# Two-layer encoder: SwiGLU, pooling, gated convolution, neighbourhood attention, layer norm

A Trainium2 kernel in Tile, and a series of changes to it. Each change is traced through the code, then its result is given.

The kernel keeps 256 tokens in two `xs` tiles of 128 partitions and runs three parts per layer: a feed-forward, the mixers and a second feed-forward, each closed by a layer norm. Every weight unit is loaded by SP and split by ACT and DVE into a high and a low float32r tile, and PE sums three products per operand pair into PSUM. The `Pacer` holds an estimated clock: `step` advances it, emits hooks that have come due and loads at most one further weight unit, while `need` forces the hooks of one tag. Four `ps_acc` banks carry attention scores and the accumulators `acc[t][n]`, and four `ps_mm` banks carry the other products and transposes. `tc.manual_schedule` names all five engines, so each follows the order in which the code emits its instructions, and tile dependencies and slot releases order the engines against each other.

## The reference

~~~python
import math
import jax, jax.numpy as jnp
from jax import lax
import numpy as np
D_MODEL = 1024
BATCH = 1
SEQ = 256
DEPTH = 2
D_FF = 2816
D_POOL = 256
POOL_WINDOWS = (2, 4, 8, 16)
POOL_GROUP = D_POOL // len(POOL_WINDOWS)
D_CONV = 256
CONV_WIDTH = 3
NA_HEADS = 8
NA_HEAD_DIM = 64
D_NA = NA_HEADS * NA_HEAD_DIM
D_MIX = D_POOL + D_CONV + D_NA
GRID_W = 64
NA_ROWS = 8
NA_COLS = 16
D_IN = D_POOL + 3 * D_CONV + 3 * D_NA
ALPHA = (2.0 * DEPTH) ** 0.25
BETA = (8.0 * DEPTH) ** -0.25
LN_EPS = 1e-5
NEG_INF = -1e30
kernel_name = "hybrid_pool_conv_natten_encoder"
def layer_norm(x, g, b):
    xf = x.astype(jnp.float32)
    mu = jnp.mean(xf, axis=-1, keepdims=True)
    var = jnp.mean(jnp.square(xf - mu), axis=-1, keepdims=True)
    y = (xf - mu) * lax.rsqrt(var + LN_EPS)
    return (y * g.astype(jnp.float32) + b.astype(jnp.float32)).astype(x.dtype)
def swiglu(x, w_gate, w_up, w_down):
    return (jax.nn.silu(x @ w_gate) * (x @ w_up)) @ w_down
def pool_mixer(u, pool_w, pool_scale):
    bsz, s, _ = u.shape
    ng = len(POOL_WINDOWS)
    uf = u.astype(jnp.float32).reshape(bsz, s, ng, POOL_GROUP)
    cs = jnp.concatenate([jnp.zeros((bsz, 1, ng, POOL_GROUP), jnp.float32),
                          jnp.cumsum(uf, axis=1)], axis=1)
    t = jnp.arange(s)
    outs = []
    for g, w in enumerate(POOL_WINDOWS):
        lo = jnp.clip(t - w // 2, 0, s)
        hi = jnp.clip(t - w // 2 + w, 0, s)
        cnt = (hi - lo).astype(jnp.float32)[None, :, None]
        mean = (cs[:, hi, g] - cs[:, lo, g]) / cnt
        outs.append(mean - uf[:, :, g])
    p = jnp.stack(outs, axis=2).astype(u.dtype)
    y = jnp.einsum('bsgc,gcd->bsgd', p, pool_w) * pool_scale.reshape(ng, POOL_GROUP)
    return y.reshape(bsz, s, D_POOL)
def gated_conv_mixer(gate_b, gate_c, h, conv_w):
    z = gate_c * h
    zp = jnp.pad(z, ((0, 0), (1, 1), (0, 0)))
    y = conv_w[0] * zp[:, :-2] + conv_w[1] * zp[:, 1:-1] + conv_w[2] * zp[:, 2:]
    return gate_b * y
def neighbourhood_attention(q, k, v, rpb):
    bsz, s, _ = q.shape
    rows = s // GRID_W
    kr = min(NA_ROWS, rows)
    shp = (bsz, rows, GRID_W, NA_HEADS, NA_HEAD_DIM)
    q, k, v = q.reshape(shp), k.reshape(shp), v.reshape(shp)
    r = jnp.arange(rows)
    row_start = jnp.clip(r - kr // 2, 0, rows - kr)
    row_idx = row_start[:, None] + jnp.arange(kr)[None, :]
    kb = k[:, row_idx]
    vb = v[:, row_idx]
    c = jnp.arange(GRID_W)
    col_start = jnp.clip(c - NA_COLS // 2, 0, GRID_W - NA_COLS)
    col_valid = (c[None, :] >= col_start[:, None]) & (c[None, :] < col_start[:, None] + NA_COLS)
    dr = row_idx - r[:, None] + (NA_ROWS - 1)
    dc = jnp.clip(c[None, :] - c[:, None], -(NA_COLS - 1), NA_COLS - 1) + (NA_COLS - 1)
    bias = rpb[:, dr[:, None, :, None], dc[None, :, None, :]]
    scores = jnp.einsum('brqhd,brikhd->bhrqik', q, kb).astype(jnp.float32) * (NA_HEAD_DIM ** -0.5)
    scores = scores + bias.astype(jnp.float32)
    scores = jnp.where(col_valid[:, None, :], scores, NEG_INF)
    p = jax.nn.softmax(scores, axis=(-2, -1)).astype(v.dtype)
    o = jnp.einsum('bhrqik,brikhd->brqhd', p, vb)
    return o.reshape(bsz, s, D_NA)
def setup_inputs(seed: int = 0) -> dict:
    key = jax.random.key(seed)
    ks = jax.random.split(key, 16)
    L, D, F = DEPTH, D_MODEL, D_FF
    nrm = lambda k, shp: jax.random.normal(k, shp, jnp.float32)
    x = nrm(ks[0], (BATCH, SEQ, D))
    ffn1_w_gate = nrm(ks[1], (L, D, F)) * D ** -0.5
    ffn1_w_up = nrm(ks[2], (L, D, F)) * D ** -0.5
    ffn1_w_down = nrm(ks[3], (L, F, D)) * (BETA * F ** -0.5)
    ffn2_w_gate = nrm(ks[4], (L, D, F)) * D ** -0.5
    ffn2_w_up = nrm(ks[5], (L, D, F)) * D ** -0.5
    ffn2_w_down = nrm(ks[6], (L, F, D)) * (BETA * F ** -0.5)
    col_scale = jnp.concatenate([
        jnp.ones((D_POOL + 2 * D_CONV,), jnp.float32),
        jnp.full((D_CONV,), BETA, jnp.float32),
        jnp.ones((2 * D_NA,), jnp.float32),
        jnp.full((D_NA,), BETA, jnp.float32)])
    w_in = nrm(ks[7], (L, D, D_IN)) * D ** -0.5 * col_scale
    pool_w = nrm(ks[8], (L, len(POOL_WINDOWS), POOL_GROUP, POOL_GROUP)) * POOL_GROUP ** -0.5
    pool_scale = 1.0 + 0.1 * nrm(ks[9], (L, D_POOL))
    conv_w = nrm(ks[10], (L, CONV_WIDTH, D_CONV)) * CONV_WIDTH ** -0.5
    rpb = 0.02 * nrm(ks[11], (L, NA_HEADS, 2 * NA_ROWS - 1, 2 * NA_COLS - 1))
    w_out = nrm(ks[12], (L, D_MIX, D)) * (BETA * D_MIX ** -0.5)
    ln_g = 1.0 + 0.05 * nrm(ks[13], (L, 3, D))
    ln_b = 0.02 * nrm(ks[14], (L, 3, D))
    return {"x": x,
            "ffn1_w_gate": ffn1_w_gate, "ffn1_w_up": ffn1_w_up, "ffn1_w_down": ffn1_w_down,
            "ffn2_w_gate": ffn2_w_gate, "ffn2_w_up": ffn2_w_up, "ffn2_w_down": ffn2_w_down,
            "w_in": w_in, "pool_w": pool_w, "pool_scale": pool_scale, "conv_w": conv_w,
            "rpb": rpb, "w_out": w_out, "ln_g": ln_g, "ln_b": ln_b}
def reference(x, ffn1_w_gate, ffn1_w_up, ffn1_w_down, ffn2_w_gate, ffn2_w_up, ffn2_w_down,
              w_in, pool_w, pool_scale, conv_w, rpb, w_out, ln_g, ln_b):
    splits = np.cumsum([D_POOL, D_CONV, D_CONV, D_CONV, D_NA, D_NA])
    for l in range(DEPTH):
        x = layer_norm(ALPHA * x + 0.5 * swiglu(x, ffn1_w_gate[l], ffn1_w_up[l], ffn1_w_down[l]),
                       ln_g[l, 0], ln_b[l, 0])
        proj = x @ w_in[l]
        u, gb, gc, h, q, k, v = jnp.split(proj, splits, axis=-1)
        y_a = pool_mixer(u, pool_w[l], pool_scale[l])
        y_b = gated_conv_mixer(gb, gc, h, conv_w[l])
        y_c = neighbourhood_attention(q, k, v, rpb[l])
        y = jnp.concatenate([y_a, y_b, y_c], axis=-1) @ w_out[l]
        x = layer_norm(ALPHA * x + y, ln_g[l, 1], ln_b[l, 1])
        x = layer_norm(ALPHA * x + 0.5 * swiglu(x, ffn2_w_gate[l], ffn2_w_up[l], ffn2_w_down[l]),
                       ln_g[l, 2], ln_b[l, 2])
    return x
_drawn_inputs = setup_inputs
def setup_inputs(seed=0):
    import zlib
    import numpy as np
    out = dict(_drawn_inputs(seed))
    spreads = {}
    factors = {'pool_scale': 2.667, 'rpb': 64.0}
    for name, (base, spread) in spreads.items():
        noise = np.random.default_rng([zlib.crc32(name.encode()), seed]).standard_normal(out[name].shape)
        drawn = base * np.exp(spread * noise) if base else spread * noise
        out[name] = __import__('jax').numpy.asarray(drawn.astype(out[name].dtype))
    for name, factor in factors.items():
        out[name] = (out[name] * factor).astype(out[name].dtype)
    return out
~~~

## The kernel

This version passes the check below.

~~~python
import math
from contextlib import ExitStack
import concourse.bass as bass
import concourse.tile as tile
from concourse import mybir
from concourse.masks import make_identity
from concourse._compat import with_exitstack
F32 = mybir.dt.float32
F32R = mybir.dt.float32r
AF = mybir.ActivationFunctionType
ALU = mybir.AluOpType
AX = mybir.AxisListType
PSUM = bass.MemoryType.PSUM
P = 128
SEQ = 256
NT = SEQ // P
D = 1024
KC = D // P
DFF = 2816
DEPTH = 2
HEADS = 8
HD = 64
GRID = 64
ROWS = SEQ // GRID
NA_COLS = 16
WINDOWS = (2, 4, 8, 16)
PADL = 8
ALPHA = (2.0 * DEPTH) ** 0.25
EPS = 1e-5
NEG = -1e30
QB = GRID // 2
KW = QB + NA_COLS // 2
KOFF = GRID - KW
WIN = KW + NA_COLS // 2
TABW = WIN + QB - 1
TAB0 = QB - NA_COLS // 2
W_SLOTS = 24
RAW_SLOTS = 4
PZ = 4
ORDER = (0, 1, 4, 5, 6, 7, 2, 3)
_BACC = {"dynamic_dma_scratch_size": 1024}
X1_AT = 4
X1_TR = 3
LN_TR = (4.5, 7.2)
GB_AT = 14.0
H_TR = 4.1
U_TR = 2.6
POOL_AT = 16.0
A_S = 1.5
A_STEP = 0.8
A_NORM = 2.6
A_TR = 1.2
A_PV = 1.4
MM512 = 0.218
MM256 = 0.1095
class Pacer:
    def __init__(self, units, load):
        self.clock = 0.0
        self.hooks = []
        self.count = 0
        self.plan = units
        self.load = load
        self.next = 0
        self.live = {}
        self.limit = W_SLOTS // 2
        self.stop = len(units)
    def at(self, delay, tag, fn):
        self.hooks.append((self.clock + delay, self.count, tag, fn))
        self.count += 1
    def run(self, due):
        while True:
            found = sorted((h for h in self.hooks if due(h)), key=lambda h: (h[0], h[1]))
            if not found:
                return
            self.hooks.remove(found[0])
            found[0][3]()
    def step(self, us):
        self.clock += us
        self.run(lambda h: h[0] <= self.clock)
        self.pump(1)
    def need(self, tag):
        self.run(lambda h: h[2] == tag)
    def emit(self):
        key, src, shape = self.plan[self.next]
        self.next += 1
        self.live[key] = self.load(src, shape)
    def pump(self, most):
        while most and self.next < self.stop and len(self.live) < self.limit:
            self.emit()
            most -= 1
    def get(self, key):
        while key not in self.live:
            assert len(self.live) < self.limit, (key, list(self.live))
            self.emit()
        return self.live[key]
    def free(self, key):
        del self.live[key]
@with_exitstack
def encoder_kernel(
    ctx: ExitStack,
    tc: tile.TileContext,
    x, f1g, f1u, f1d, f2g, f2u, f2d,
    w_in, pool_w, pool_scale, conv_w, rpb, w_out, ln_g, ln_b,
    out,
):
    nc = tc.nc
    PE, ACT, DVE, POOL, SP = nc.tensor, nc.scalar, nc.vector, nc.gpsimd, nc.sync
    cp = ctx.enter_context(tc.tile_pool(name="cp", bufs=1))
    rawp = ctx.enter_context(tc.tile_pool(name="rawp", bufs=RAW_SLOTS))
    wp = ctx.enter_context(tc.tile_pool(name="wp", bufs=W_SLOTS))
    hp = ctx.enter_context(tc.tile_pool(name="hp", bufs=6))
    xp = ctx.enter_context(tc.tile_pool(name="xp", bufs=1))
    tp = ctx.enter_context(tc.tile_pool(name="tp", bufs=5))
    ap_ = ctx.enter_context(tc.tile_pool(name="ap", bufs=6))
    bp = ctx.enter_context(tc.tile_pool(name="bp", bufs=1))
    sp = ctx.enter_context(tc.tile_pool(name="sp", bufs=4))
    ps_acc = ctx.enter_context(tc.tile_pool(name="ps_acc", bufs=4, space=PSUM))
    ps_mm = ctx.enter_context(tc.tile_pool(name="ps_mm", bufs=4, space=PSUM))
    ctx.enter_context(tc.manual_schedule(engines={PE.engine, ACT.engine, DVE.engine, POOL.engine, SP.engine}))
    counter = [0]
    def nm(s):
        counter[0] += 1
        return f"{s}_{counter[0]}"
    def f32(t):
        return t.bitcast(F32)
    def dram(ap, offset, dims):
        return bass.AP(tensor=ap.tensor, offset=ap.offset + offset, ap=dims)
    def mirrored(v):
        dims = [list(d) for d in v.ap]
        step, n = dims[-1]
        dims[-1] = [-step, n]
        return bass.AP(tensor=v.tensor, offset=v.offset + (n - 1) * step, ap=dims)
    def halves(n):
        return [slice(i * n // 2, (i + 1) * n // 2) for i in range(2)]
    def bank(tag="mm"):
        pool = ps_mm if tag == "mm" else ps_acc
        return pool.tile([P, 512], F32, tag=tag, name=nm(tag))
    def unit_tiles(shape):
        raw = rawp.tile([P, 1024], F32, tag="raw", name=nm("raw"))
        hi = wp.tile([P, 1024], F32R, tag="w", name=nm("whi"))
        lo = wp.tile([P, 1024], F32R, tag="w", name=nm("wlo"))
        return [t.rearrange("p (a b) -> p a b", a=shape[0]) for t in (raw, hi, lo)]
    def split(raw, hi, lo):
        ACT.copy(hi, raw)
        DVE.tensor_tensor(lo, raw, f32(hi), ALU.subtract)
    def load(src, shape):
        raw, hi, lo = unit_tiles(shape)
        SP.dma_start(raw, src)
        split(raw, hi, lo)
        return hi, lo
    def col_units(key, w, c0, cols):
        k = 1024 // cols
        return [
            (
                (*key, i),
                w[i * k * P : (i + 1) * k * P, c0 : c0 + cols].rearrange("(k p) c -> p k c", p=P),
                (k, cols),
            )
            for i in range(KC // k)
        ]
    def row_unit(key, w, f):
        return [((*key, f), w[f * P : (f + 1) * P, :].rearrange("p (a b) -> p a b", a=2), (2, 512))]
    NCH = DFF // P
    NPAIR = NCH // 2
    TAIL = 3
    def behind(p):
        return [q for q in ([0, 1] if p == 2 else [p - 1]) if q < NPAIR - TAIL]
    def ffn_plan(key, wg, wu, wd):
        units = col_units((*key, "g", 0), wg, 0, 512) + col_units((*key, "u", 0), wu, 0, 512)
        for p in range(2, NPAIR):
            units += col_units((*key, "g", p), wg, p * 256, 256)
            units += col_units((*key, "u", p), wu, p * 256, 256)
            for q in behind(p):
                units += row_unit((*key, "d"), wd, 2 * q) + row_unit((*key, "d"), wd, 2 * q + 1)
        for f in range(2 * (NPAIR - TAIL), NCH):
            units += row_unit((*key, "d"), wd, f)
        return units
    PROJ = {"q0": 1024, "k0": 1536, "q1": 1280, "k1": 1792, "gc": 512, "h": 768}
    def mixer_plan(key, wi, wo):
        units = col_units((*key, "v"), wi, 2048, 512) + col_units((*key, "ug"), wi, 0, 512)
        for name, c0 in PROJ.items():
            units += col_units((*key, name), wi, c0, 256)
        for c in ORDER:
            units += row_unit((*key, "o"), wo, c)
        return units
    units, starts = [], [0]
    for l in range(DEPTH):
        for part in (
            ffn_plan((l, 0), f1g[l], f1u[l], f1d[l]),
            mixer_plan((l, 1), w_in[l], w_out[l]),
            ffn_plan((l, 2), f2g[l], f2u[l], f2d[l]),
        ):
            units += part
            starts.append(len(units))
    pc = Pacer(units, load)
    xs = [xp.tile([P, D], F32, tag=f"x{t}", name=nm("x")) for t in range(NT)]
    def load_x(t, h):
        SP.dma_start(xs[t][:, halves(D)[h]], x[0, t * P : (t + 1) * P, halves(D)[h]])
    key0, src0, shape0 = units[0]
    first = unit_tiles(shape0)
    for h in range(2):
        load_x(0, h)
        SP.dma_start(first[0][:, h], src0[:, h])
    ident = cp.tile([P, P], F32, tag="ident", name="ident")
    make_identity(nc, ident)
    half_t = cp.tile([P, 1], F32, tag="half", name="half_t")
    POOL.memset(half_t, -0.5)
    def new_xT():
        hi = xp.tile([P, KC, SEQ], F32R, tag="xhi", name=nm("xhi"))
        lo = xp.tile([P, KC, SEQ], F32R, tag="xlo", name=nm("xlo"))
        return hi, lo
    def transpose_x(t, half, xT):
        ts = slice(t * P, (t + 1) * P)
        tr = bank().rearrange("p (a b) -> p a b", a=4)
        for j in range(4):
            kc = half * 4 + j
            PE.transpose(tr[:, j, :], xs[t][:, kc * P : (kc + 1) * P], ident)
        ks = slice(half * 4, half * 4 + 4)
        ACT.copy(xT[0][:, ks, ts], tr)
        DVE.tensor_tensor(xT[1][:, ks, ts], tr, f32(xT[0][:, ks, ts]), ALU.subtract)
    def x_stat(ps, key, cols, t, xT, free):
        k = 1024 // cols
        ts = slice(t * P, (t + 1) * P)
        for i in range(KC // k):
            x_stat_unit(ps, key, i, cols, ts, xT)
            if free:
                pc.free((*key, i))
            if i < KC // k - 1:
                pc.step(3 * k * MM512)
    def x_stat_unit(ps, key, i, cols, ts, xT):
        k = 1024 // cols
        hi, lo = pc.get((*key, i))
        for j in range(k):
            kc = i * k + j
            PE.matmul(ps, xT[0][:, kc, ts], hi[:, j, :], start=(kc == 0), stop=False)
            PE.matmul(ps, xT[1][:, kc, ts], hi[:, j, :], start=False, stop=False)
            PE.matmul(ps, xT[0][:, kc, ts], lo[:, j, :], start=False, stop=(kc == KC - 1))
    def w_stat(ps, key, xT):
        for ft in range(2):
            c = slice(ft * P, (ft + 1) * P)
            for i in range(2):
                hi, lo = pc.get((*key, i))
                for j in range(4):
                    kc = i * 4 + j
                    o = ps[:, ft * SEQ : (ft + 1) * SEQ]
                    PE.matmul(o, hi[:, j, c], xT[0][:, kc, :], start=(kc == 0), stop=False)
                    PE.matmul(o, hi[:, j, c], xT[1][:, kc, :], start=False, stop=False)
                    PE.matmul(o, lo[:, j, c], xT[0][:, kc, :], start=False, stop=(kc == KC - 1))
                if ft == 1:
                    pc.free((*key, i))
                if ft == 0 or i == 0:
                    pc.step(12 * MM256)
    def r_stat(ps, key, act, t, n, first, last):
        hi, lo = pc.get(key)
        ts = slice(t * P, (t + 1) * P)
        PE.matmul(ps, act[0][:, ts], hi[:, n, :], start=first, stop=False)
        PE.matmul(ps, act[1][:, ts], hi[:, n, :], start=False, stop=False)
        PE.matmul(ps, act[0][:, ts], lo[:, n, :], start=False, stop=last)
    gbs = []
    def load_gb(l, i):
        g = xp.tile([P, D], F32, tag="lng", name=nm("lng"))
        b = xp.tile([P, D], F32, tag="lnb", name=nm("lnb"))
        SP.dma_start(g, dram(ln_g, (l * 3 + i) * D, [[0, P], [1, D]]))
        SP.dma_start(b, dram(ln_b, (l * 3 + i) * D, [[0, P], [1, D]]))
        gbs.append((g, b))
    hs = halves(D)
    def ln_stats(t, n, acc, stats):
        xt = xs[t][:, hs[n]]
        DVE.scalar_tensor_tensor(xt, xt, ALPHA, acc, ALU.mult, ALU.add)
        DVE.bn_stats(stats[:, n, :], xt)
    def ln_rest(t, stats, store):
        g, b = gbs[-1]
        xt = xs[t]
        mv = sp.tile([P, 2], F32, tag="mv", name=nm("mv"))
        rs = sp.tile([P, 1], F32, tag="rs", name=nm("rs"))
        DVE.bn_aggr(mv, stats.rearrange("p a b -> p (a b)"))
        POOL.tensor_scalar(rs, mv[:, 1:2], EPS, None, ALU.add)
        POOL.tensor_tensor(rs, rs, half_t, ALU.pow)
        for h in range(2):
            DVE.scalar_tensor_tensor(xt[:, hs[h]], xt[:, hs[h]], mv[:, 0:1], g[:, hs[h]], ALU.subtract, ALU.mult)
        for c in hs:
            DVE.scalar_tensor_tensor(xt[:, c], xt[:, c], rs[:, 0:1], b[:, c], ALU.mult, ALU.add)
            if store:
                SP.dma_start(out[0, t * P : (t + 1) * P, c], xt[:, c])
    def finish(keys, act, acc, last_key, next_gb, store, stop):
        nT = None if store else new_xT()
        for t in range(NT):
            stats = sp.tile([P, 2, 6], F32, tag="stats", name=nm("stats"))
            by_half = t == 0 or store
            if not by_half:
                pc.stop = stop
            for c in keys[:2] if by_half else keys:
                for n in range(2):
                    r_stat(acc[t][n], c, act(c), t, n, False, c == last_key)
                    if t == 1 and n == 1:
                        pc.free(c)
                    pc.step(3 * MM512)
            for n in range(2):
                for c in keys[2:] if by_half else ():
                    r_stat(acc[t][n], c, act(c), t, n, False, c == last_key)
                    if t == 1 and n == 1:
                        pc.free(c)
                    if n == 0 or c != last_key:
                        pc.step(3 * MM512)
                    else:
                        pc.clock += 3 * MM512
                ln_stats(t, n, acc[t][n], stats)
            ln_rest(t, stats, store)
            pc.stop = len(units)
            if not store:
                for h in range(2):
                    pc.at(LN_TR[t] + 0.6 * h, f"x{t}", lambda t=t, h=h: transpose_x(t, h, nT))
        if next_gb:
            pc.at(GB_AT, "gb", lambda: load_gb(*next_gb))
        return nT
    def new_h():
        return hp.tile([P, 2, 2, SEQ], F32R, tag="h", name=nm("hT"))
    def silu(gate):
        sg = tp.tile([P, 512], F32, tag="t", name=nm("sg"))
        ACT.activation(sg, gate, AF.Silu)
        return sg
    def gated(up, sg):
        hf = tp.tile([P, 512], F32, tag="t", name=nm("hf"))
        DVE.scalar_tensor_tensor(hf, up, 0.5, sg, ALU.mult, ALU.mult)
        return hf
    def ffn(key, xT, next_gb, stop, store=False):
        hts = {0: new_h(), 1: new_h()}
        def gated_transposed(t, gate, up):
            hf = gated(up, gate[0])
            def tr_():
                tr = bank().rearrange("p (a b) -> p a b", a=4)
                for j in range(4):
                    PE.transpose(tr[:, j, :], hf[:, j * P : (j + 1) * P], ident)
                ts = slice(t * P, (t + 1) * P)
                for q in range(2):
                    src = tr[:, 2 * q : 2 * q + 2, :]
                    ACT.copy(hts[q][:, 0, :, ts], src)
                    DVE.tensor_tensor(hts[q][:, 1, :, ts], src, f32(hts[q][:, 0, :, ts]), ALU.subtract)
            pc.at(H_TR, "h", tr_)
        gk, uk = (*key, "g", 0), (*key, "u", 0)
        if key == (0, 0):
            for h in range(2):
                transpose_x(0, h, xT)
                split(*[f[:, h] for f in first])
            pc.live[key0] = first[1:]
            pc.next = 1
            pc.pump(X1_AT - 1)
            for h in range(2):
                load_x(1, h)
            res = []
            for k in (gk, uk):
                ps = [bank() for _ in range(NT)]
                seq = [(i, t) for i in range(4) for t in range(NT)]
                if k is gk:
                    seq = [(i, 0) for i in range(X1_AT)] + [(i, 1) for i in range(X1_AT)] + seq[2 * X1_AT :]
                for at, (i, t) in enumerate(seq):
                    if k is gk and at == X1_TR:
                        for h in range(2):
                            transpose_x(1, h, xT)
                    x_stat_unit(ps[t], k, i, 512, slice(t * P, (t + 1) * P), xT)
                    if t == 1:
                        pc.free((*k, i))
                    if not (k is gk and t == 0 and i < X1_AT):
                        pc.step(6 * MM512)
                res.append([silu(p) for p in ps] if k is gk else ps)
            for t in range(NT):
                gated_transposed(t, (res[0][t],), res[1][t])
            pc.step(0)
        else:
            for t in range(NT):
                pc.need(f"x{t}")
                gate = bank()
                x_stat(gate, gk, 512, t, xT, t == 1)
                sg = silu(gate)
                pc.step(6 * MM512)
                up = bank()
                x_stat(up, uk, 512, t, xT, t == 1)
                gated_transposed(t, (sg,), up)
                pc.step(6 * MM512)
        acc = [[None, None], [None, None]]
        def act(k):
            f = k[-1]
            return [hts[f // 2][:, i, f % 2, :] for i in range(2)]
        for p in range(2, NPAIR):
            gate = bank()
            w_stat(gate, (*key, "g", p), xT)
            sg = silu(gate)
            pc.step(12 * MM256)
            up = bank()
            w_stat(up, (*key, "u", p), xT)
            hT = hts[p] = new_h()
            hf = gated(up, sg).rearrange("p (a b) -> p a b", a=2)
            ACT.copy(hT[:, 0], hf)
            DVE.tensor_tensor(hT[:, 1], hf, f32(hT[:, 0]), ALU.subtract)
            pc.step(12 * MM256)
            pc.need("h")
            for q in behind(p):
                for f in (2 * q, 2 * q + 1):
                    k = (*key, "d", f)
                    for t in range(NT):
                        for n in range(2):
                            if acc[t][n] is None:
                                acc[t][n] = bank("acc")
                            r_stat(acc[t][n], k, act(k), t, n, f == 0, False)
                        if t == 1:
                            pc.free(k)
                        pc.step(6 * MM512)
        keys = [(*key, "d", f) for f in range(2 * (NPAIR - TAIL), NCH)]
        return finish(keys, act, acc, keys[-1], next_gb, store, stop)
    consts = {}
    def setup():
        icnt = cp.tile([P, 2, SEQ], F32, tag="icnt", name="icnt")
        for g, w in enumerate(WINDOWS):
            ps_, j = (g % 2) * 64, g // 2
            region = icnt[ps_ : ps_ + 64, j, :]
            POOL.memset(region, 1.0 / w)
            for t in list(range(w // 2)) + list(range(SEQ - w // 2 + 1, SEQ)):
                cnt = min(t - w // 2 + w, SEQ) - max(t - w // 2, 0)
                POOL.memset(icnt[ps_ : ps_ + 64, j, t : t + 1], 1.0 / cnt)
        mask = cp.tile([P, 2, KW], F32, tag="mask", name="mask")
        POOL.memset(mask, 0.0)
        half = NA_COLS // 2
        for r in range(ROWS):
            for b in range(2):
                m = mask[r * QB : (r + 1) * QB, b, :]
                off = b * KOFF - b * QB - (QB - 1)
                low = m if b == 0 else m[:, 0 : GRID - NA_COLS - KOFF]
                n = low.shape[-1]
                POOL.affine_select(
                    out=low, in_=low, pattern=[[1, n]], compare_op=ALU.is_ge, fill=NEG,
                    base=off + half, channel_multiplier=1,
                )
                k0 = NA_COLS if b == 0 else 0
                high = m[:, k0:KW]
                POOL.affine_select(
                    out=high, in_=high, pattern=[[-1, KW - k0]], compare_op=ALU.is_ge, fill=NEG,
                    base=half - 1 - off - k0, channel_multiplier=-1,
                )
        pw = cp.tile([P, DEPTH, 2, P], F32, tag="pw", name="pw")
        POOL.memset(pw, 0.0)
        rows = cp.tile([16, P], F32, tag="rows", name="rows")
        for l in range(DEPTH):
            for e in range(2):
                for j in range(2):
                    SP.dma_start(
                        pw[e * 64 : (e + 1) * 64, l, j, e * 64 : (e + 1) * 64], pool_w[l, 2 * j + e, :, :]
                    )
        SP.dma_start(rows[0:12, :], conv_w.rearrange("l w (t p) -> (l w t) p", p=P))
        SP.dma_start(rows[12:16, :], pool_scale.rearrange("l (t p) -> (l t) p", p=P))
        cw = cp.tile([P, 16], F32, tag="cw", name="cw")
        def columns():
            trp = bank()[:, 0:16]
            PE.transpose(trp, rows, ident[0:16, 0:16])
            DVE.tensor_copy(cw, trp)
        pc.at(30, "cw", columns)
        tab = ap_.tile([P, 7 * TABW], F32, tag="a", name="tab")
        tabv = tab[0:16, :].rearrange("p (a b) -> p a b", a=7)
        POOL.memset(tab[0:16, :], 0.0)
        SP.dma_start(
            tabv[:, :, TAB0 : TAB0 + 2 * NA_COLS - 1],
            rpb.rearrange("l h r c -> (l h) r c")[:, 4:11, :],
        )
        tabs = []
        for r in range(ROWS):
            dt_ = tc.dram_tile([DEPTH * HEADS, ROWS, TABW], F32, name=f"tab{r}")
            pc.at(20 + 2 * r, "tab", lambda r=r, dt_=dt_: SP.dma_start(dt_, tabv[:, ROWS - 1 - r : 2 * ROWS - 1 - r, :]))
            tabs.append(dt_)
        pz = []
        for i in range(PZ):
            z = cp.tile([P, 2, ROWS, GRID], F32, tag=f"pz{i}", name=f"pz{i}")
            POOL.memset(z, 0.0)
            pz.append(z)
        consts.update(pz=pz, npz=0)
        consts.update(icnt=icnt, mask=mask, pw=pw, cw=cw, tabs=tabs)
    def load_bias(l, q):
        n = 4 * ROWS
        rv = bp.tile([P, n, WIN], F32, tag="rbias", name=nm("rbias"))
        for r in range(ROWS):
            SP.dma_start(
                rv[r * QB : (r + 1) * QB, :, :],
                dram(consts["tabs"][r], (l * HEADS + 4 * q) * ROWS * TABW, [[1, QB], [TABW, n], [1, WIN]]),
            )
        bias = bp.tile([P, 2, n, KW], F32, tag="bias", name=nm("bias"))
        for b in range(2):
            sh = (WIN - KW) * (1 - b)
            POOL.tensor_tensor(
                bias[:, b], rv[:, :, sh : sh + KW],
                consts["mask"][:, b : b + 1, :].to_broadcast([P, n, KW]), ALU.add,
            )
        return bias
    def mixers(l, xT, next_gb, stop):
        key = (l, 1)
        icnt, pw, cw = consts["icnt"], consts["pw"], consts["cw"]
        ys = [None] * 4
        def new_y(i):
            ys[i] = hp.tile([P, 2, 2, SEQ], F32R, tag="h", name=nm("yT"))
        v = hp.tile([P, NT, 512], F32, tag="h", name=nm("v"))
        U = ap_.tile([P, 2, SEQ + 2 * PADL], F32, tag="a", name=nm("U"))
        GB = ap_.tile([P, 2, SEQ], F32, tag="a", name=nm("GB"))
        POOL.memset(U[:, :, 0:PADL], 0.0)
        POOL.memset(U[:, :, PADL + SEQ :], 0.0)
        biases = {0: load_bias(l, 0)}
        def pool_means():
            S2 = ap_.tile([P, 2, 272], F32, tag="a", name=nm("S2"))
            POOL.tensor_tensor(S2[:, :, 1:272], U[:, :, 0:271], U[:, :, 1:272], ALU.add)
            S4 = ap_.tile([P, 2, 272], F32, tag="a", name=nm("S4"))
            POOL.tensor_tensor(S4[:, :, 2:271], S2[:, :, 1:270], S2[:, :, 3:272], ALU.add)
            S8 = ap_.tile([P, 2, 272], F32, tag="a", name=nm("S8"))
            POOL.tensor_tensor(S8[:, 0, 4:269], S4[:, 1, 2:267], S4[:, 1, 6:271], ALU.add)
            POOL.tensor_tensor(S8[64:, 1, 8:265], S8[64:, 0, 4:261], S8[64:, 0, 12:269], ALU.add)
            wn = slice(PADL, PADL + SEQ)
            pT = ap_.tile([P, 2, SEQ], F32, tag="a", name=nm("pT"))
            POOL.tensor_tensor(pT[0:64, 0, :], S2[0:64, 0, wn], icnt[0:64, 0, :], ALU.mult)
            POOL.tensor_tensor(pT[64:, 0, :], S4[64:, 0, wn], icnt[64:, 0, :], ALU.mult)
            POOL.tensor_tensor(pT[0:64, 1, :], S8[0:64, 0, wn], icnt[0:64, 1, :], ALU.mult)
            POOL.tensor_tensor(pT[64:, 1, :], S8[64:, 1, wn], icnt[64:, 1, :], ALU.mult)
            POOL.tensor_tensor(pT, pT, U[:, :, wn], ALU.subtract)
            def product():
                ps = bank().rearrange("p (a b) -> p a b", a=2)
                for j in range(2):
                    PE.matmul(ps[:, j, :], pw[:, l, j, :], pT[:, j, :], start=True, stop=True)
                ya = ap_.tile([P, 2, SEQ], F32, tag="a", name=nm("ya"))
                for j in range(2):
                    c = 12 + l * 2 + j
                    ACT.activation(ya[:, j, :], ps[:, j, :], AF.Copy, scale=cw[:, c : c + 1])
                new_y(0)
                ACT.copy(ys[0][:, 0], ya)
                DVE.tensor_tensor(ys[0][:, 1], ya, f32(ys[0][:, 0]), ALU.subtract)
            pc.at(POOL_AT, "ya", product)
        for t in range(NT):
            pc.need(f"x{t}")
            pv = bank()
            x_stat(pv, (*key, "v"), 512, t, xT, t == 1)
            ACT.copy(v[:, t, :], pv)
            pc.step(6 * MM512)
            pu = bank()
            x_stat(pu, (*key, "ug"), 512, t, xT, t == 1)
            un = tp.tile([P, 512], F32, tag="t", name=nm("un"))
            ACT.copy(un, pu)
            def spread(t=t, un=un):
                tr = bank().rearrange("p (a b) -> p a b", a=4)
                for j in range(4):
                    PE.transpose(tr[:, j, :], un[:, j * P : (j + 1) * P], ident)
                ACT.copy(U[:, :, PADL + t * P : PADL + (t + 1) * P], tr[:, 0:2, :])
                DVE.tensor_copy(GB[:, :, t * P : (t + 1) * P], tr[:, 2:4, :])
                if t == 1:
                    pool_means()
            pc.at(U_TR, "u", spread)
            pc.step(6 * MM512)
        def proj(name):
            ps = bank()
            w_stat(ps, (*key, name), xT)
            return ps.rearrange("p (a b) -> p a b", a=2)
        def conv_mixer(z):
            s = ap_.tile([P, 2, SEQ], F32, tag="a", name=nm("cs"))
            for j in range(2):
                tap = [cw[:, (l * 3 + k) * 2 + j : (l * 3 + k) * 2 + j + 1] for k in range(3)]
                DVE.tensor_scalar(s[:, j, :], z[:, j, 0:SEQ], tap[0], None, ALU.mult)
                for k in (1, 2):
                    DVE.scalar_tensor_tensor(s[:, j, :], z[:, j, k : k + SEQ], tap[k], s[:, j, :], ALU.mult, ALU.add)
            DVE.tensor_tensor(s, s, GB, ALU.mult)
            new_y(1)
            ACT.copy(ys[1][:, 0], s)
            DVE.tensor_tensor(ys[1][:, 1], s, f32(ys[1][:, 0]), ALU.subtract)
        def attention(j, qT, kT, q):
            st = {}
            new = [consts["pz"][(consts["npz"] + e) % PZ] for e in range(2)]
            consts["npz"] += 2
            tag = f"a{q}"
            def inner(z, b):
                return z[:, b, :, b * KOFF : b * KOFF + KW]
            def scores():
                S = [bank("acc")[:, 0 : 2 * ROWS * KW].rearrange("p (b n) -> p b n", b=2) for _ in range(2)]
                kv = kT.rearrange("p j (r c) -> p j r c", c=GRID)
                for b in range(2):
                    for e in range(2):
                        pr = slice(e * 64, e * 64 + 64)
                        PE.matmul(
                            S[e][:, b, :], qT[pr, j, b, :], kv[pr, j, :, b * KOFF : b * KOFF + KW],
                            start=True, stop=True,
                        )
                st["sm"] = []
                for e in range(2):
                    hh = 2 * j + e
                    Sb = tp.tile([P, 2, ROWS * KW], F32, tag="t", name=nm("Sb"))
                    bv = biases[q][:, :, hh * ROWS : (hh + 1) * ROWS, :].rearrange("p b i k -> p b (i k)")
                    DVE.tensor_tensor(Sb, S[e], bv, ALU.add)
                    mx = sp.tile([P, 2], F32, tag="mx", name=nm("mx"))
                    DVE.tensor_reduce(mx, Sb, AX.X, ALU.max, negate=True)
                    sm = sp.tile([P, 2], F32, tag="sm", name=nm("sm"))
                    for b in range(2):
                        ACT.activation(
                            inner(new[e], b), Sb[:, b, :].rearrange("p (i k) -> p i k", k=KW),
                            AF.Exp, bias=mx[:, b : b + 1], accum_out=sm[:, b : b + 1],
                        )
                    st["sm"].append(sm)
                pc.at(A_NORM, tag, normalise)
            def normalise():
                for e in range(2):
                    sm = st["sm"][e]
                    DVE.reciprocal(sm, sm)
                    for b in range(2):
                        DVE.tensor_scalar(inner(new[e], b), inner(new[e], b), sm[:, b : b + 1], None, ALU.mult)
                pc.at(A_TR, tag, transposed)
            def transposed():
                st["PT"] = []
                for e in range(2):
                    tr = bank().rearrange("p (a b) -> p a b", a=2)
                    for kc in range(2):
                        for b in range(2):
                            PE.transpose(
                                tr[:, kc, b * P : (b + 1) * P],
                                new[e][:, b, 2 * kc : 2 * kc + 2, :].rearrange("p r c -> p (r c)"), ident,
                            )
                    t_ = tp.tile([P, 2, SEQ], F32, tag="t", name=nm("PT"))
                    ACT.copy(t_, tr)
                    st["PT"].append(t_)
                pc.at(A_PV, tag, weighted)
            def weighted():
                po = bank()[:, 0:SEQ].rearrange("p (b r c) -> p b r c", b=2, r=ROWS)
                for kc in range(2):
                    for e in range(2):
                        c0 = (4 * q + 2 * j + e) * HD
                        PE.matmul(
                            po[e * 64 : e * 64 + 64], v[:, kc, c0 : c0 + HD], st["PT"][e][:, kc, :],
                            start=(kc == 0), stop=(kc == 1),
                        )
                if ys[2 + q] is None:
                    new_y(2 + q)
                y = ys[2 + q]
                for b in range(2):
                    src = mirrored(po[:, b])
                    dst = [
                        y[:, i, j, :].rearrange("p (r c) -> p r c", c=GRID)[:, :, b * QB : (b + 1) * QB]
                        for i in range(2)
                    ]
                    ACT.copy(dst[0], src)
                    DVE.tensor_tensor(dst[1], src, f32(dst[0]), ALU.subtract)
            return scores
        def qk(q):
            pq = proj(f"q{q}")
            qT = hp.tile([P, 2, 2, P], F32, tag="qk", bufs=4, name=nm("qT"))
            for j in range(2):
                for b in range(2):
                    src = mirrored(pq[:, j, :].rearrange("p (r c) -> p r c", c=GRID)[:, :, b * QB : (b + 1) * QB])
                    ACT.mul(qT[:, j, b, :].rearrange("p (r c) -> p r c", c=QB), src, HD ** -0.5)
            pc.step(12 * MM256)
            pk = proj(f"k{q}")
            kT = hp.tile([P, 2, SEQ], F32, tag="qk", bufs=4, name=nm("kT"))
            ACT.copy(kT, pk)
            first = attention(0, qT, kT, q)
            second = attention(1, qT, kT, q)
            pc.at(A_S, f"a{q}", first)
            pc.at(A_S + A_STEP, f"a{q}", second)
            pc.step(12 * MM256)
        qk(0)
        pc.at(A_S + A_STEP + 2, "bias1", lambda: biases.update({1: load_bias(l, 1)}))
        qk(1)
        p_ = proj("gc")
        gc = ap_.tile([P, 2, SEQ], F32, tag="a", name=nm("gc"))
        ACT.copy(gc, p_)
        pc.step(12 * MM256)
        p_ = proj("h")
        z = ap_.tile([P, 2, SEQ + 2], F32, tag="a", name=nm("z"))
        POOL.memset(z[:, :, 0:1], 0.0)
        POOL.memset(z[:, :, SEQ + 1 :], 0.0)
        DVE.tensor_tensor(z[:, :, 1 : SEQ + 1], p_, gc, ALU.mult)
        conv_mixer(z)
        pc.step(12 * MM256)
        acc = [[None, None], [None, None]]
        def act(k):
            c = k[-1]
            return [ys[c // 2][:, i, c % 2, :] for i in range(2)]
        keys = [(*key, "o", c) for c in ORDER]
        pc.need("ya")
        pc.need("a0")
        for k in keys[:2]:
            for t in range(NT):
                for n in range(2):
                    if acc[t][n] is None:
                        acc[t][n] = bank("acc")
                    r_stat(acc[t][n], k, act(k), t, n, k == keys[0], False)
                if t == 1:
                    pc.free(k)
                pc.step(6 * MM512)
        pc.need("a1")
        return finish(keys[2:], act, acc, keys[-1], next_gb, False, stop)
    pc.at(20, "gb", lambda: load_gb(0, 0))
    pc.at(24, "setup", setup)
    xT = new_xT()
    order = [(l, i) for l in range(DEPTH) for i in range(3)] + [None]
    for i, (l, part) in enumerate(order[:-1]):
        nxt = order[i + 1]
        if part == 1:
            xT = mixers(l, xT, nxt, starts[i + 1] + 8)
        else:
            xT = ffn((l, part), xT, nxt, starts[i + 1] + 8, store=nxt is None)
_INS = [
    "x", "ffn1_w_gate", "ffn1_w_up", "ffn1_w_down", "ffn2_w_gate", "ffn2_w_up", "ffn2_w_down",
    "w_in", "pool_w", "pool_scale", "conv_w", "rpb", "w_out", "ln_g", "ln_b",
]
_OUTS = [((1, SEQ, D), "float32")]
def kernel(**inputs):
    import numpy as _np
    import concourse.bacc as _bacc
    import concourse.tile as _tile
    from concourse import mybir as _mybir
    from concourse.bass_utils import run_bass_kernel_spmd as _run
    nc = _bacc.Bacc("TRN2", target_bir_lowering=False, num_devices=1, **_BACC)
    arrays, args = {}, []
    for name in _INS:
        a = _np.ascontiguousarray(inputs[name])
        arrays[f"in_{name}_dram"] = a
        args.append(nc.dram_tensor(f"in_{name}_dram", a.shape, _mybir.dt.from_np(a.dtype), kind="ExternalInput").ap())
    for i, (shape, dtype) in enumerate(_OUTS):
        dt = _mybir.dt.from_np(_np.dtype(dtype))
        args.append(nc.dram_tensor(f"out_{i}_dram", shape, dt, kind="ExternalOutput").ap())
    with _tile.TileContext(nc) as tc:
        encoder_kernel(tc, *args)
    r = _run(nc, [arrays], core_ids=[0])
    got = tuple(r.results[0][f"out_{i}_dram"] for i in range(len(_OUTS)))
    return got[0]
~~~

## The check

Each version is built for the chip and then run in the instruction-level simulator with its race detector on. The run must end, and the outputs must be finite and agree with the reference within bounds. A version can fail by a data race (a PSUM bank conflict among them), a semaphore race, a deadlock, NaN or inf, wrong values, a read of memory that it has not written, or a refusal by the build. The simulator fills memory that was never written with NaN and refuses most reads of bytes that still belong to an earlier tile. Tile gives a tile its slot at its first write; tiles of one tag take their slots in the order in which the code first writes them, while other ready work may be reordered; a deadlock over slots is found when the kernel is built.

## Change 1, to the kernel above

~~~diff
--- before.py
+++ after.py
@@ -114,8 +114,8 @@
     ap_ = ctx.enter_context(tc.tile_pool(name="ap", bufs=6))
     bp = ctx.enter_context(tc.tile_pool(name="bp", bufs=1))
     sp = ctx.enter_context(tc.tile_pool(name="sp", bufs=4))
-    ps_acc = ctx.enter_context(tc.tile_pool(name="ps_acc", bufs=4, space=PSUM))
-    ps_mm = ctx.enter_context(tc.tile_pool(name="ps_mm", bufs=4, space=PSUM))
+    ps_one = ctx.enter_context(tc.tile_pool(name="ps_one", bufs=4, space=PSUM))
+    ps_two = ctx.enter_context(tc.tile_pool(name="ps_two", bufs=2, space=PSUM))
     ctx.enter_context(tc.manual_schedule(engines={PE.engine, ACT.engine, DVE.engine, POOL.engine, SP.engine}))
     counter = [0]
     def nm(s):
@@ -132,9 +132,10 @@
         return bass.AP(tensor=v.tensor, offset=v.offset + (n - 1) * step, ap=dims)
     def halves(n):
         return [slice(i * n // 2, (i + 1) * n // 2) for i in range(2)]
-    def bank(tag="mm"):
-        pool = ps_mm if tag == "mm" else ps_acc
-        return pool.tile([P, 512], F32, tag=tag, name=nm(tag))
+    def bank(tag="acc"):
+        return ps_one.tile([P, 512], F32, tag="acc", name=nm(tag))
+    def banks():
+        return ps_two.tile([P, 2, 2, SEQ], F32, tag="mm", name=nm("mm"))
     def unit_tiles(shape):
         raw = rawp.tile([P, 1024], F32, tag="raw", name=nm("raw"))
         hi = wp.tile([P, 1024], F32R, tag="w", name=nm("whi"))
~~~

The change replaces pools ps_acc and ps_mm with ps_one, whose four slots serve every bank() call under tag "acc", and ps_two, whose two-bank tiles come from a new helper banks(). Two things are to be checked: whether ps_one and ps_two together stay within the eight PSUM banks, and whether four "acc" slots suffice for acc[t][n] plus each gate, up and tr written while those accumulators are live.

A ps_one tile is `[P, 512]` in `F32`: 2 KiB per partition, one bank, and `bufs=4` makes four banks. A ps_two tile is `[P, 2, 2, SEQ]`, which is 4 KiB or two banks, and `bufs=2` makes four more. At most the two pools fill the eight banks; no line of this version calls `banks()`.

In `ffn` at p = 2, `behind(2)` gives [0, 1], and the first down products run `acc[t][n] = bank("acc")` for four (t, n) pairs. These tiles hold all four "acc" slots until `ln_stats` in `finish` reads them, after the product of the last key, f = 21.

At p = 3, `gate = bank()` asks for a fifth slot of the tag at `PE.matmul(o, hi[:, j, c], xT[0][:, kc, :], start=(kc == 0), stop=False)`. That matmul waits for an accumulator's release. The release needs `ln_stats`, which needs the product of f = 21, which reads `hts[10]`. That tile comes from gate and up tiles that take "acc" slots only after the p = 3 gate. Five tiles against four slots close the circle.

Verdict: it deadlocks.

Result: the version deadlocked.

~~~text
DeadlockException: Deadlock detected!
Tile acc_116_705 (needed by I-706, InstMatmult from kernel.py::247) is waiting for a slot of tag 'acc' of pool 'ps_one' (bufs=4); all of that tag's slots are held by acc_100_629, acc_101_633, acc_102_637, acc_103_641.
Tile whi_118_743 (needed by I-746, InstTensorCopy from kernel.py::145) is waiting for a slot of tag 'w' of pool 'wp' (bufs=24); all of that tag's slots are held by whi_105_646, whi_108_664, whi_111_682, whi_114_700, whi_68_343, whi_72_362, whi_75_380, whi_78_398, whi_86_440, whi_90_459, whi_93_601, whi_98_624, wlo_106_647, wlo_109_665, wlo_112_683, wlo_115_701, wlo_69_344, wlo_73_363, wlo_76_381, wlo_79_399, wlo_87_441, wlo_91_460, wlo_94_602, wlo_99_625.
[cut]
~~~

## Change 2, to the kernel above

~~~diff
--- before.py
+++ after.py
@@ -206,9 +206,8 @@
     half_t = cp.tile([P, 1], F32, tag="half", name="half_t")
     POOL.memset(half_t, -0.5)
     def new_xT():
-        hi = xp.tile([P, KC, SEQ], F32R, tag="xhi", name=nm("xhi"))
-        lo = xp.tile([P, KC, SEQ], F32R, tag="xlo", name=nm("xlo"))
-        return hi, lo
+        both = xp.tile([P, 2, KC, SEQ], F32R, tag="xT", name=nm("xT"))
+        return both[:, 0], both[:, 1], both
     def transpose_x(t, half, xT):
         ts = slice(t * P, (t + 1) * P)
         tr = bank().rearrange("p (a b) -> p a b", a=4)
~~~

The change puts the high and low parts of the transposed activations in one tile of tag "xT" and makes new_xT return its two views and the whole tile. Two things are to be checked: whether every use of xT[0] and xT[1] addresses the same elements through the views, and whether the last reads of the old tile precede transpose_x's first write to the next in the single slot.

`both` has shape `[P, 2, KC, SEQ]`, so `both[:, 0]` and `both[:, 1]` are each `[P, KC, SEQ]`, 8 KiB per partition, with the low half starting 2048 elements after the high half. `transpose_x` writes `[:, ks, ts]` of each view, `x_stat_unit` reads `[:, kc, ts]` and `w_stat` reads `[:, kc, :]`. All index partition, chunk and token within a view, so each read meets the elements that were written, and the halves never overlap.

`finish` calls `new_xT()`, but the slot is taken at the first write, `ACT.copy(xT[0][:, ks, ts], tr)`, inside a hook registered after `ln_rest`. The old tile's last readers are PE products: the up tile of p = 10 in `ffn`, and `proj("h")` in `mixers`. Both are emitted before `finish` is entered.

The copy waits for the old tile's release, which needs only accesses emitted before `finish`, and none of them touches the new tile. The single slot changes hands without a circle.

Verdict: it passes the check.

Result: the version passed the check.

## Change 3, to the kernel above

~~~diff
--- before.py
+++ after.py
@@ -274,7 +274,7 @@
         mv = sp.tile([P, 2], F32, tag="mv", name=nm("mv"))
         rs = sp.tile([P, 1], F32, tag="rs", name=nm("rs"))
         DVE.bn_aggr(mv, stats.rearrange("p a b -> p (a b)"))
-        POOL.tensor_scalar(rs, mv[:, 1:2], EPS, None, ALU.add)
+        DVE.tensor_scalar(rs, mv[:, 1:2], EPS, None, ALU.add)
         POOL.tensor_tensor(rs, rs, half_t, ALU.pow)
         for h in range(2):
             DVE.scalar_tensor_tensor(xt[:, hs[h]], xt[:, hs[h]], mv[:, 0:1], g[:, hs[h]], ALU.subtract, ALU.mult)
~~~

The change moves the addition of EPS to the variance in ln_rest from POOL to DVE, leaving the power on POOL. Two things are to be checked: whether POOL.tensor_tensor with ALU.pow is ordered after the DVE write of rs it now reads, and whether DVE.tensor_scalar reads mv[:, 1:2] only after DVE.bn_aggr has written it.

`DVE.tensor_scalar(rs, mv[:, 1:2], EPS, None, ALU.add)` is now the first writer of `rs`, and `POOL.tensor_tensor(rs, rs, half_t, ALU.pow)` reads and rewrites the same `[P, 1]` tile. The access history of `rs` records this as a read after a write across two engines, so POOL waits on a semaphore for the DVE write. The closing `DVE.scalar_tensor_tensor` with `rs[:, 0:1]` waits for the power in the same way. The first place holds: the power sees variance plus `EPS`, and the scaling sees the power.

`DVE.bn_aggr` writes the two columns of `mv`, and the moved addition reads column 1 on the same engine. The Trainium skill, "VectorE: DVE Perf Modes", states that the pipeline drain does not make such a read safe and that a semaphore does. `mv` is a tracked tile, so its write and read form a recorded dependency with a wait, whichever engine issues the read. The second place holds, and the immediate, operands and partition range are unchanged.

Verdict: it passes the check.

Result: the version passed the check.

## Change 4, to the kernel above

~~~diff
--- before.py
+++ after.py
@@ -605,7 +605,7 @@
             def transposed():
                 st["PT"] = []
                 for e in range(2):
-                    tr = bank().rearrange("p (a b) -> p a b", a=2)
+                    tr = bank("acc").rearrange("p (a b) -> p a b", a=2)
                     for kc in range(2):
                         for b in range(2):
                             PE.transpose(
@@ -617,7 +617,7 @@
                     st["PT"].append(t_)
                 pc.at(A_PV, tag, weighted)
             def weighted():
-                po = bank()[:, 0:SEQ].rearrange("p (b r c) -> p b r c", b=2, r=ROWS)
+                po = bank("acc")[:, 0:SEQ].rearrange("p (b r c) -> p b r c", b=2, r=ROWS)
                 for kc in range(2):
                     for e in range(2):
                         c0 = (4 * q + 2 * j + e) * HD
~~~

The change takes attention's transpose tile tr and output tile po from ps_acc instead of ps_mm. Two things are to be checked: whether every tr and po of tag a1 is written and read before the output projection's four acc[t][n] occupy ps_acc, and whether S, tr and po each receive their last read within the hook that allocates them, so that later "acc" tiles can take their slots.

Hooks run inside `pc.step`, which advances 12 * 0.1095 = 1.314 here. Let T be the clock when `qk(1)` registers its two pairs of heads at T + 1.5 and T + 2.3. The next seven steps, in `qk(1)`, "gc" and "h", fall at T + 1.314, 2.628, 3.942, 5.256, 6.570, 7.884 and 9.198. Both `scores` run at 2.628, `normalise` (due 5.228) at 5.256, `transposed` (due 6.456) at 6.570 and `weighted` (due 7.970) at 9.198. That last step lies inside `w_stat` of `proj("h")`, before the loop with `acc[t][n] = bank("acc")`. The first place holds: no tr or po of a1 follows the accumulators.

Each S is read by `DVE.tensor_tensor(Sb, S[e], bv, ALU.add)` in `scores`, each tr by `ACT.copy(t_, tr)` in `transposed`, and po by the ACT copy and DVE subtraction in `weighted`. The three steps write four S, four tr and two po against four slots. Every release depends on reads that the tile's own hook emits, and no hook writes more than two of these tiles, so the second place holds and no wait runs backwards.

Verdict: it passes the check.

Result: the version passed the check.

## Change 5, on top of change 2

~~~diff
--- before.py
+++ after.py
@@ -52,7 +52,7 @@
 A_TR = 1.2
 A_PV = 1.4
 MM512 = 0.218
-MM256 = 0.1095
+MM768 = 0.347
 class Pacer:
     def __init__(self, units, load):
         self.clock = 0.0
@@ -114,8 +114,8 @@
     ap_ = ctx.enter_context(tc.tile_pool(name="ap", bufs=6))
     bp = ctx.enter_context(tc.tile_pool(name="bp", bufs=1))
     sp = ctx.enter_context(tc.tile_pool(name="sp", bufs=4))
-    ps_acc = ctx.enter_context(tc.tile_pool(name="ps_acc", bufs=4, space=PSUM))
-    ps_mm = ctx.enter_context(tc.tile_pool(name="ps_mm", bufs=4, space=PSUM))
+    ps_one = ctx.enter_context(tc.tile_pool(name="ps_one", bufs=4, space=PSUM))
+    ps_two = ctx.enter_context(tc.tile_pool(name="ps_two", bufs=2, space=PSUM))
     ctx.enter_context(tc.manual_schedule(engines={PE.engine, ACT.engine, DVE.engine, POOL.engine, SP.engine}))
     counter = [0]
     def nm(s):
@@ -132,9 +132,10 @@
         return bass.AP(tensor=v.tensor, offset=v.offset + (n - 1) * step, ap=dims)
     def halves(n):
         return [slice(i * n // 2, (i + 1) * n // 2) for i in range(2)]
-    def bank(tag="mm"):
-        pool = ps_mm if tag == "mm" else ps_acc
-        return pool.tile([P, 512], F32, tag=tag, name=nm(tag))
+    def bank(tag="acc"):
+        return ps_one.tile([P, 512], F32, tag="acc", name=nm(tag))
+    def banks():
+        return ps_two.tile([P, 2, 2, SEQ], F32, tag="mm", name=nm("mm"))
     def unit_tiles(shape):
         raw = rawp.tile([P, 1024], F32, tag="raw", name=nm("raw"))
         hi = wp.tile([P, 1024], F32R, tag="w", name=nm("whi"))
@@ -241,14 +242,22 @@
                 hi, lo = pc.get((*key, i))
                 for j in range(4):
                     kc = i * 4 + j
-                    o = ps[:, ft * SEQ : (ft + 1) * SEQ]
-                    PE.matmul(o, hi[:, j, c], xT[0][:, kc, :], start=(kc == 0), stop=False)
-                    PE.matmul(o, hi[:, j, c], xT[1][:, kc, :], start=False, stop=False)
-                    PE.matmul(o, lo[:, j, c], xT[0][:, kc, :], start=False, stop=(kc == KC - 1))
+                    PE.matmul(
+                        ps[:, ft], hi[:, j, c], xT[2][:, :, kc, :],
+                        start=(kc == 0), stop=False, skip_group_check=True,
+                    )
+                    PE.matmul(
+                        ps[:, ft, 0], lo[:, j, c], xT[0][:, kc, :],
+                        start=False, stop=(kc == KC - 1), skip_group_check=True,
+                    )
                 if ft == 1:
                     pc.free((*key, i))
                 if ft == 0 or i == 0:
-                    pc.step(12 * MM256)
+                    pc.step(4 * MM768)
+    def lower(ps, scale=1.0):
+        t = tp.tile([P, 2, SEQ], F32, tag="t", name=nm("lw"))
+        ACT.activation(t, ps[:, :, 1], AF.Copy, scale=scale)
+        return t
     def r_stat(ps, key, act, t, n, first, last):
         hi, lo = pc.get(key)
         ts = slice(t * P, (t + 1) * P)
@@ -381,17 +390,21 @@
             f = k[-1]
             return [hts[f // 2][:, i, f % 2, :] for i in range(2)]
         for p in range(2, NPAIR):
-            gate = bank()
+            gate = banks()
             w_stat(gate, (*key, "g", p), xT)
-            sg = silu(gate)
-            pc.step(12 * MM256)
-            up = bank()
+            sg = lower(gate)
+            DVE.tensor_tensor(sg, gate[:, :, 0], sg, ALU.add)
+            ACT.activation(sg, sg, AF.Silu)
+            pc.step(4 * MM768)
+            up = banks()
             w_stat(up, (*key, "u", p), xT)
             hT = hts[p] = new_h()
-            hf = gated(up, sg).rearrange("p (a b) -> p a b", a=2)
+            hf = lower(up, 0.5)
+            DVE.scalar_tensor_tensor(hf, up[:, :, 0], 0.5, hf, ALU.mult, ALU.add)
+            DVE.tensor_tensor(hf, hf, sg, ALU.mult)
             ACT.copy(hT[:, 0], hf)
             DVE.tensor_tensor(hT[:, 1], hf, f32(hT[:, 0]), ALU.subtract)
-            pc.step(12 * MM256)
+            pc.step(4 * MM768)
             pc.need("h")
             for q in behind(p):
                 for f in (2 * q, 2 * q + 1):
@@ -547,9 +560,9 @@
             pc.at(U_TR, "u", spread)
             pc.step(6 * MM512)
         def proj(name):
-            ps = bank()
+            ps = banks()
             w_stat(ps, (*key, name), xT)
-            return ps.rearrange("p (a b) -> p a b", a=2)
+            return ps
         def conv_mixer(z):
             s = ap_.tile([P, 2, SEQ], F32, tag="a", name=nm("cs"))
             for j in range(2):
@@ -638,34 +651,40 @@
             return scores
         def qk(q):
             pq = proj(f"q{q}")
+            ql = lower(pq, HD ** -0.5)
             qT = hp.tile([P, 2, 2, P], F32, tag="qk", bufs=4, name=nm("qT"))
+            DVE.scalar_tensor_tensor(ql, pq[:, :, 0], HD ** -0.5, ql, ALU.mult, ALU.add)
             for j in range(2):
                 for b in range(2):
-                    src = mirrored(pq[:, j, :].rearrange("p (r c) -> p r c", c=GRID)[:, :, b * QB : (b + 1) * QB])
-                    ACT.mul(qT[:, j, b, :].rearrange("p (r c) -> p r c", c=QB), src, HD ** -0.5)
-            pc.step(12 * MM256)
+                    src = mirrored(ql[:, j, :].rearrange("p (r c) -> p r c", c=GRID)[:, :, b * QB : (b + 1) * QB])
+                    ACT.copy(qT[:, j, b, :].rearrange("p (r c) -> p r c", c=QB), src)
+            pc.step(4 * MM768)
             pk = proj(f"k{q}")
             kT = hp.tile([P, 2, SEQ], F32, tag="qk", bufs=4, name=nm("kT"))
-            ACT.copy(kT, pk)
+            kl = lower(pk)
+            DVE.tensor_tensor(kT, pk[:, :, 0], kl, ALU.add)
             first = attention(0, qT, kT, q)
             second = attention(1, qT, kT, q)
             pc.at(A_S, f"a{q}", first)
             pc.at(A_S + A_STEP, f"a{q}", second)
-            pc.step(12 * MM256)
+            pc.step(4 * MM768)
         qk(0)
         pc.at(A_S + A_STEP + 2, "bias1", lambda: biases.update({1: load_bias(l, 1)}))
         qk(1)
         p_ = proj("gc")
         gc = ap_.tile([P, 2, SEQ], F32, tag="a", name=nm("gc"))
-        ACT.copy(gc, p_)
-        pc.step(12 * MM256)
+        gl = lower(p_)
+        DVE.tensor_tensor(gc, p_[:, :, 0], gl, ALU.add)
+        pc.step(4 * MM768)
         p_ = proj("h")
+        hl = lower(p_)
         z = ap_.tile([P, 2, SEQ + 2], F32, tag="a", name=nm("z"))
         POOL.memset(z[:, :, 0:1], 0.0)
         POOL.memset(z[:, :, SEQ + 1 :], 0.0)
-        DVE.tensor_tensor(z[:, :, 1 : SEQ + 1], p_, gc, ALU.mult)
+        DVE.tensor_tensor(hl, p_[:, :, 0], hl, ALU.add)
+        DVE.tensor_tensor(z[:, :, 1 : SEQ + 1], hl, gc, ALU.mult)
         conv_mixer(z)
-        pc.step(12 * MM256)
+        pc.step(4 * MM768)
         acc = [[None, None], [None, None]]
         def act(k):
             c = k[-1]
~~~

The change makes w_stat multiply hi against both halves of xT[2] in one matmul into two-bank tiles, sums the halves through lower, and serves all bank() calls from ps_one. Two things are to be checked: whether ps[:, ft, 0] and ps[:, ft, 1] accumulate every product exactly once, and whether ps_one's four slots hold acc[t][n] plus any bank() tile written meanwhile, such as trp in columns.

`ps[:, ft]` is 2 * 256 fp32, one 2 KiB bank. For each of eight kc, the first matmul adds `hi` times both halves of `xT[2]` over 512 columns, and the second adds `lo` times `xT[0]` into columns 0 to 255. By the Trainium skill, "PSUM — Partial Sum Buffer", the start flag clears the written bits of the bank, and later matmuls add where a bit is set. `start=(kc == 0)` stands on the wide matmul alone, so every product enters once.

Twelve start-up steps of 1.308 bring the clock to 15.696, and six of 4 * 0.347 = 1.388 bring it to 24.024. There `setup` runs and sets `columns` for 54.024. The four `acc[t][n]` are first written from 26.8 to 28.108 and fill ps_one. Clock 53.6 ends p = 3, and the first step in the p = 4 gate reaches 54.988.

So `PE.transpose(trp, rows, ident[0:16, 0:16])` asks for a fifth slot. PE, under `manual_schedule`, holds every later down product behind it. `ln_stats` needs the one for f = 21, and only `ln_stats` frees a slot.

Verdict: it deadlocks.

Result: the version deadlocked.

~~~text
DeadlockException: Deadlock detected!
Tile acc_139_826 (needed by I-827, InstMatmult from kernel.py::465) is waiting for a slot of tag 'acc' of pool 'ps_one' (bufs=4); all of that tag's slots are held by acc_100_604, acc_101_608, acc_102_612, acc_99_600.
Tile whi_141_846 (needed by I-849, InstTensorCopy from kernel.py::145) is waiting for a slot of tag 'w' of pool 'wp' (bufs=24); all of that tag's slots are held by whi_104_617, whi_107_635, whi_110_653, whi_113_671, whi_117_702, whi_121_720, whi_125_753, whi_130_775, whi_133_794, whi_136_812, whi_92_574, whi_97_595, wlo_105_618, wlo_108_636, wlo_111_654, wlo_114_672, wlo_118_703, wlo_122_721, wlo_126_754, wlo_131_776, wlo_134_795, wlo_137_813, wlo_93_575, wlo_98_596.
[cut]
~~~
